# A change to a kernel

A Trainium2 kernel in raw Bass. Each change is traced through the code before it is run; then its result is given, and at the end why.

## The inputs

From the reference program:

~~~python
D_MODEL = 1024
BATCH = 1
SEQ = 256
DEPTH = 2
DEC_BATCH = 8
DEC_SEQ = 1
PAST_LEN = 2048
PAGE_SIZE = 128
N_RET_LAYERS = (DEPTH + 1) // 2
N_HG_LAYERS = DEPTH // 2
RET_HEADS = 4
RET_DK = D_MODEL // RET_HEADS
RET_DV = 2 * D_MODEL // RET_HEADS
RET_QK = RET_HEADS * RET_DK
RET_V = RET_HEADS * RET_DV
HG_EXPAND = 128
HG_HEADS = D_MODEL // HG_EXPAND
HG_DK = HG_EXPAND
HG_DV = D_MODEL // HG_HEADS
HG_W = HG_HEADS * HG_DK
D_FF = 2816
N_EXPERTS = 8
TOP_K = 2
D_FF_EXPERT = 3584
CHUNK = 64
ROPE_THETA = 10000.0
NORM_EPS = 1e-6
GN_EPS = 1e-5
kernel_name = "retnet_hgrn2_hybrid_moe_step"
F32 = jnp.float32
_drawn_inputs = setup_inputs
def setup_inputs(seed: int = 0) -> dict:
    key = jax.random.key(seed)
    ks = jax.random.split(key, 24)
    nrm = lambda k, shape, s: jax.random.normal(k, shape, F32) * s
    d = D_MODEL
    return {
        "x_prompt": nrm(ks[0], (BATCH, SEQ, d), 1.0),
        "x_sample": nrm(ks[1], (DEC_BATCH, DEC_SEQ, d), 1.0),
        "state_retention": nrm(ks[2], (N_RET_LAYERS, DEC_BATCH, RET_HEADS, RET_DK, RET_DV), 0.1),
        "state_hgrn": nrm(ks[3], (N_HG_LAYERS, DEC_BATCH, HG_HEADS, HG_DK, HG_DV), 0.5),
        "norm_mix_g": 1.0 + nrm(ks[4], (DEPTH, d), 0.02),
        "norm_ffn_g": 1.0 + nrm(ks[5], (DEPTH, d), 0.02),
        "final_norm_g": 1.0 + nrm(ks[6], (d,), 0.02),
        "ret_w_in": nrm(ks[7], (N_RET_LAYERS, d, 2 * RET_QK + 2 * RET_V), d ** -0.5),
        "ret_gn_g": 1.0 + nrm(ks[8], (N_RET_LAYERS, RET_V), 0.02),
        "ret_w_out": nrm(ks[9], (N_RET_LAYERS, RET_V, d), RET_V ** -0.5),
        "hg_w_in": nrm(ks[10], (N_HG_LAYERS, d, 4 * HG_W), d ** -0.5),
        "hg_lb_param": 1.0 + nrm(ks[11], (DEPTH, HG_W), 0.1),
        "hg_norm_g": 1.0 + nrm(ks[12], (N_HG_LAYERS, HG_HEADS * HG_DV), 0.02),
        "hg_w_out": nrm(ks[13], (N_HG_LAYERS, HG_HEADS * HG_DV, d), (HG_HEADS * HG_DV) ** -0.5),
        "ffn_w_gate": nrm(ks[14], (N_RET_LAYERS, d, D_FF), d ** -0.5),
        "ffn_w_up": nrm(ks[15], (N_RET_LAYERS, d, D_FF), d ** -0.5),
        "ffn_w_down": nrm(ks[16], (N_RET_LAYERS, D_FF, d), D_FF ** -0.5),
        "moe_router": nrm(ks[17], (N_HG_LAYERS, d, N_EXPERTS), d ** -0.5),
        "moe_w_gate": nrm(ks[18], (N_HG_LAYERS, N_EXPERTS, d, D_FF_EXPERT), d ** -0.5),
        "moe_w_up": nrm(ks[19], (N_HG_LAYERS, N_EXPERTS, d, D_FF_EXPERT), d ** -0.5),
        "moe_w_down": nrm(ks[20], (N_HG_LAYERS, N_EXPERTS, D_FF_EXPERT, d), D_FF_EXPERT ** -0.5),
    }
def setup_inputs(seed=0):
    import zlib
    import numpy as np
    out = dict(_drawn_inputs(seed))
    spreads = {}
    factors = {}
    for name, (base, spread) in spreads.items():
        noise = np.random.default_rng([zlib.crc32(name.encode()), seed]).standard_normal(out[name].shape)
        drawn = base * np.exp(spread * noise) if base else spread * noise
        out[name] = __import__('jax').numpy.asarray(drawn.astype(out[name].dtype))
    for name, factor in factors.items():
        out[name] = (out[name] * factor).astype(out[name].dtype)
    return out
~~~

## The kernel

This version passes the check below. Parts that the changes do not touch are left out, as marked.

~~~python
from contextlib import ExitStack
import numpy as np
import concourse.bass as bass
from concourse import mybir
ALU = mybir.AluOpType
ACT = mybir.ActivationFunctionType
F32 = mybir.dt.float32
F32R = mybir.dt.float32r
I32 = mybir.dt.int32
U32 = mybir.dt.uint32
AX = mybir.AxisListType
P = 128
D = 1024
KD = D // P
NP_ = 256
NS = 8
NT = NP_ + NS
PAST = 2048
RH, RDK, RDV = 4, 256, 512
HH = 8
FF = 2816
FT = FF // P
NE, FE = 8, 3584
C = 96
ROUNDS = -(-NT // C)
CHUNK = 64
NEPS, GEPS = 1e-6, 1e-5
PIECE = 4096
RING = 7
DRING = 5
FPL = 4
UNITS = 4
EXPERT = (("g", 0, 0), ("g", 0, 1), ("u", 0, 0), ("u", 0, 1), ("g", 1, 0), ("g", 1, 1), ("u", 1, 0), ("u", 1, 1),
          ("d", 0, 0), ("d", 0, 1), ("g", 2, 0), ("g", 2, 1), ("u", 2, 0), ("u", 2, 1), ("d", 1, 0), ("d", 1, 1),
          ("g", 3, 0), ("u", 3, 0), ("d", 2, 0), ("d", 2, 1), ("d", 3, 0))
EP = len(EXPERT)
HALF = PIECE // 2
NHALF = 2 * EP
HSLOTS = 3
AHEAD = 2
CONST = {}
_at = 0
for _n, _w in (("ident", P), ("mean_d", P), ("eps", 2),
               ("cos", NT), ("sin", NT), ("dmask", RH * 256), ("dout", 2 * RH), ("mean_gn", P), ("ones", P), ("col_gn", 64), ("col_hg", 64), ("rowsel", 8 * P),
               ("ltri", P), ("slot", C), ("exp8", 8), ("valid", 3), ("reset", NP_), ("lvl", 7 * P)):
    CONST[_n] = (_at, _at + _w)
    _at += _w
NCONST = _at
FIRST = CONST["cos"][0]
def constants():
    c = np.zeros((P, NCONST), np.float32)
    def put(name, v):
        a, b = CONST[name]
        c[:v.shape[0], a:b] = v.reshape(v.shape[0], -1)
    f = np.float32
    half = RDK // 2
    inv = np.power(f(10000.0), -np.arange(half, dtype=f) / f(half)).astype(f)
    pos = np.concatenate([np.arange(NP_), PAST + np.zeros(NS)]).astype(f)
    ang = (pos[None, :] * inv[:, None]).astype(f)
    put("cos", np.cos(ang))
    put("sin", np.sin(ang))
    lg = np.log1p(-np.exp2(-5.0 - np.arange(RH)))
    s, t = np.arange(P)[:, None], np.arange(P)[None, :]
    scale = RDK ** -0.5
    dm = np.zeros((P, RH, 2, P))
# ... lines 66 to 73 left out
    put("dout", do.astype(f))
    put("ident", np.eye(P, dtype=f))
    put("mean_d", np.full((P, P), 1.0 / D, f))
    put("mean_gn", np.full((P, P), 1.0 / RDV, f))
    put("ones", np.ones((P, P), f))
    put("col_gn", np.broadcast_to(np.eye(8) / RDV, (P, 8, 8)).astype(f))
    put("col_hg", np.broadcast_to(np.eye(8) / P, (P, 8, 8)).astype(f))
    put("rowsel", np.broadcast_to(np.eye(8)[:, :, None], (8, 8, P)).astype(f))
    put("ltri", (s < t).astype(f))
    put("slot", np.broadcast_to(np.arange(C), (P, C)).astype(f))
    put("exp8", np.broadcast_to(np.arange(8), (P, 8)).astype(f))
    va = np.ones((P, 3), f)
# ... lines 86 to 89 left out
    for l in range(7):
        m = 1 << l
        lv[:, l] = (s // (2 * m) == t // (2 * m)) & (s % (2 * m) < m) & (t % (2 * m) >= m)
    put("lvl", lv)
    put("eps", np.broadcast_to(np.array([NEPS, GEPS]), (P, 2)).astype(f))
    return c
GAMMA = [float(np.float32(1.0 - 2.0 ** (-5 - h))) for h in range(RH)]
VEC = {"mix": 0, "ffn": 16, "gn": 32, "hgn": 48, "lb": 56}
NVEC = 72
RWI_ORDER = (0, 2, 4, 5, 1, 3, 6, 7, 8, 9, 10, 11)
QK_TILES = [[2 * h, 2 * h + 1, 8 + 2 * h, 9 + 2 * h] for h in range(RH)]
UNIT_START, UNIT_LAG = 9, 2
def units_after(tile):
    return [u for u in range(NS * RH) if UNIT_START + u * 11 // 10 == tile]
def fills():
    order = []
    add = order.append
# ... lines 107 to 112 left out
    def tile(kind, i):
        nonlocal n
        add(((kind, i), n % 4))
        n += 1
    m = 0
    def ret_tile(kind, i):
        nonlocal m
        add(((kind, i), m % 3))
        m += 1
# ... lines 122 to 182 left out
    for j in range(12):
        add((("tok", j), j % 6))
    add((("lg", 0), 6))
    add((("rk", 0), 7))
    count = [0] * 8
    out = {}
# ... lines 189 to 193 left out
def hybrid_step(nc, ins, outs):
    FILL, BANKS = fills()
    with ExitStack() as ctx:
        def sb(name, shape, dt=F32, scope=ctx):
            return scope.enter_context(nc.sbuf_tensor(name, shape, dt))
        def sem(name):
            return ctx.enter_context(nc.semaphore(name))
        cst = sb("cst", [P, NCONST])
        vec = sb("vec", [P, NVEC])
        lbt = sb("lbt", [P, 8, 8])
# ... lines 204 to 221 left out
        hide_parts = sb("hide_parts", [P, 2 * 8 * C], F32R)
        earena = sb("expert_arena", [P, 9776])
        ps = ctx.enter_context(nc.psum_tensor("ps", [P, 8, 512], F32))
        def piece(s):
            return ring[:, s * PIECE:(s + 1) * PIECE]
        def cc(name):
            a, b = CONST[name]
            return cst[:, a:b]
        ident, ones = cc("ident"), cc("ones")
        cos, sin = cc("cos"), cc("sin")
        dmask = cc("dmask").rearrange("p (h t) -> p h t", h=RH)
        dout = cc("dout").rearrange("p (s h) -> p s h", s=2)
        col_gn = cc("col_gn").rearrange("p (h m) -> p h m", h=8)
        col_hg = cc("col_hg").rearrange("p (h m) -> p h m", h=8)
        rowsel = cc("rowsel").rearrange("p (h m) -> p h m", h=8)
        lvl = cc("lvl").bitcast(I32).rearrange("p (l m) -> p l m", l=7)
        eps_n, eps_g = cc("eps")[:, 0:1], cc("eps")[:, 1:2]
        def part(tensor, a, *shape):
            n = int(np.prod(shape))
            v = tensor[:, a:a + n]
            if len(shape) == 2:
                return v.rearrange("p (a b) -> p a b", a=shape[0])
            if len(shape) == 3:
                return v.rearrange("p (a b c) -> p a b c", a=shape[0], b=shape[1])
            return v
# ... lines 247 to 291 left out
        fsmp = part(small, 64, 8, 8)
        tots = part(small, 128, 4, 8)
        x_tok = part(earena, 0, 3, D)
        h_tok = part(earena, 3072, 3, D)
        gsel = part(earena, 6144, 3, C)
        act_g = part(earena, 6432, D)
        hide = part(earena, 7456, D)
        frees_at = 9264
        gfin = cst[:, CONST["dmask"][0]:CONST["dmask"][1]]
        y_out = cst[:, CONST["rowsel"][0]:CONST["rowsel"][1]]
        xe_hi = part(xe_parts, 0, 8, C)
        xe_lo = part(xe_parts, 8 * C, 8, C)
        hide_hi = part(hide_parts, 0, 8, C)
        hide_lo = part(hide_parts, 8 * C, 8, C)
        RB = frees_at
        w_rt = part(earena, RB, 8, 8)
        lg = part(earena, RB + 64, 3, 8)
        prb = part(earena, RB + 88, 3, 8)
        m8 = part(earena, RB + 112, 3, 8)
        ix = earena[:, RB + 136:RB + 160].bitcast(U32).rearrange("p (a b) -> p a b", a=3)
        ixf = part(earena, RB + 160, 3, 8)
        oa = part(earena, RB + 184, 3, 8)
        ob = part(earena, RB + 208, 3, 8)
        mm_ = part(earena, RB + 232, 3, 8)
        rk = part(earena, RB + 256, 4, 8)
        r1 = part(earena, RB + 288, 3, 8)
        reff = part(earena, RB + 312, 3, ROUNDS * 8 + 8)
        wab = part(earena, RB + 440, 3, 4)
        va = part(earena, RB + 452, 2, 3)
        vt = part(earena, RB + 458, 2, 3)
        rowf = part(earena, RB + 464, 2, 3)
        rowi = earena[:, RB + 470:RB + 476].bitcast(U32).rearrange("p (a b) -> p a b", a=2)
        nrf = part(earena, RB + 476, 4)
        nri = earena[:, RB + 480:RB + 481].bitcast(I32)
        red3 = part(earena, RB + 484, 3)
        fsum = part(earena, RB + 488, 3)
        frs = part(earena, RB + 492, 3)
        ya = part(ring, 0, 3, D)
        yb = part(ring, 3072, 3, D)
        yf = part(ring, 6144, 3, D)
        ysq = part(ring, 9216, D)
        v_scr = nc.dram_tensor("v_scr", (NS, 2048), F32)
        i_scr = nc.dram_tensor("i_scr", (NS, D), F32)
        y_scr = nc.dram_tensor("y_scr", ((ROUNDS * NE + 1) * C, D), F32)
        s_x = sem("tokens_loaded")
        s_c = sem("constants_loaded")
        s_c2 = sem("further_constants_loaded")
        s_v = sem("vectors_loaded")
        bank_full = [sem(f"bank_full{b}") for b in range(8)]
        bank_free = [sem(f"bank_free{b}") for b in range(8)]
        arrived = [sem(f"piece_arrived{s}") for s in range(DRING)]
        moe_arrived = [sem(f"expert_piece_arrived{s}") for s in range(RING)]
        lb_in = sem("bound_shifted")
# ... lines 345 to 382 left out
        hu_new = sem("hunit_updated")
        hu_pe = sem("hunit_multiplied")
        hu_out = [sem(f"hunit_stored{j}") for j in range(2)]
        rt_in = sem("router_loaded")
        e_ok = sem("softmax_exp")
        mask_ok = sem("choice_ready")
        route_ok = sem("rounds_ready")
        rows_ok = sem("output_rows_ready")
        sel_ok = sem("selection_ready")
        xg_full = sem("gathered")
        xe_hi_ok = sem("expert_x_high")
        xe_ok = sem("expert_x_low")
        gate_ok = sem("expert_silu_ready")
        hide_ok = sem("expert_hidden_ready")
        t_full = sem("expert_hidden_turned")
        hide_hi_ok = sem("expert_hidden_high")
        hide_lo_ok = sem("expert_hidden_low")
        w_hi_ok = sem("expert_weights_high_ready")
        w_lo_ok = sem("expert_weights_low_ready")
# ... lines 402 to 412 left out
        def bank(name, parts=P):
            return ps[0:parts, FILL[name][0], :]
        def filled(eng, name):
            b, k = FILL[name]
            eng.wait_ge(bank_full[b], k + 1)
        def frees(ins, name):
            ins.then_inc(bank_free[FILL[name][0]], 1)
        def freed(eng, name):
            b, k = FILL[name]
            eng.wait_ge(bank_free[b], k + 1)
# ... lines 423 to 440 left out
        HG_ORDER = (1, 2, 0, 3)
# ... lines 442 to 447 left out
        NDENSE = len(dense)
# ... lines 449 to 471 left out
        NB = len(blocks)
        def block_raw(n):
            _, p_, off, nk, col, k0, k1, _ = blocks[n]
            v = piece(where[p_])[:, off:off + nk * 256].rearrange("p (k n) -> p k n", k=nk)
            return v[:, k0:k1, col:col + P]
        def block_part(tensor, n):
            _, _, _, _, _, k0, k1, _ = blocks[n]
            return tensor[:, n % FPL, 0:P * (k1 - k0)].rearrange("p (k n) -> p k n", k=k1 - k0)
        def block_closes(n):
            kind, _ = blocks[n][0]
            return kind != "fd" or blocks[n][6] + blocks[n][7] == FT
        moe_g = ins["moe_w_gate"][0].rearrange("e (k p) n -> p e k n", p=P)
        moe_u = ins["moe_w_up"][0].rearrange("e (k p) n -> p e k n", p=P)
        def moe_source(e, kind, c, z):
            if kind == "d":
                rows = ins["moe_w_down"][0][bass.ds(e, 1), D * c:min(D * c + D, FE), :]
                return rows.rearrange("e (p j) n -> p e (j n)", p=P)[:, :, PIECE * z:PIECE * z + PIECE]
            w = moe_g if kind == "g" else moe_u
            if c < 3:
                return w[:, bass.ds(e, 1), 4 * z:4 * z + 4, D * c:D * c + D]
            return w[:, bass.ds(e, 1), :, 3 * D:FE]
        def moe_dest(kind, c, t):
            v = piece(t % RING)
            if kind == "d":
                return v.rearrange("p (e n) -> p e n", e=1)
            return v.rearrange("p (e k n) -> p e k n", e=1, k=4 if c < 3 else 8)
        def half_raw(g):
            a = (g // 2 % RING) * PIECE + (g % 2) * HALF
            return ring[:, a:a + HALF]
        def half_lo(g):
            a = (g % 2) * HALF
            return ring_lo[g // 2 % RING][:, a:a + HALF]
        def half_hi(g):
            a = (g % HSLOTS) * HALF
            return w_hi_mem[:, a:a + HALF]
        def last_half(kind, c):
            return 2 * max(t for t, (k, c_, _) in enumerate(EXPERT) if (k, c_) == (kind, c)) + 1
        AFTER_G = {last_half("g", c) + AHEAD: c for c in range(4)}
        AFTER_U = {last_half("u", c) + AHEAD: c for c in range(4)}
        AFTER_T = {last_half("g", c + 1) + AHEAD: c for c in range(3)}
        AFTER_T3 = last_half("d", 2) - 2 + AHEAD
        AFTER_XB = last_half("d", 2) + AHEAD
        T_BANKS = 7
        def turned(c, z):
            return 2 * c + z + 1
        def bank_t(z):
            return ps[:, 6 + z, 0:4 * C].rearrange("p (a s) -> p a s", a=4)
        ret_in = ins["state_retention"][0].rearrange("b h (k p) e -> b h p k e", p=P)
        ret_out = outs["ret_s"][0].rearrange("b h (k p) e -> b h p k e", p=P)
        ret_pout = outs["ret_p"][0, 0].rearrange("h (k p) e -> h p k e", p=P)
        hg_in = ins["state_hgrn"][0].rearrange("b h d e -> b d h e")
        hg_out = outs["hg_s"][0].rearrange("b h d e -> b d h e")
        hg_pout = outs["hg_p"][0, 0].rearrange("h d e -> d h e")
        block = ctx.enter_context(nc.Block())
        V_STORES = (16, 48, 64, 96)
        def unit_of(u):
            return u % NS, u // NS
        @block.sync
        def _(sp):
            sp.wait_ge(s_x, 32)
            sp.wait_ge(s_c, 16)
            for n, (name, loads) in enumerate(dense):
                if n >= DRING:
                    filled(sp, last_tile[dense[n - DRING][0]])
                for src, k, w, off in loads:
                    dst = piece(n % DRING)[:, off:off + k * w].rearrange("p (k n) -> p k n", k=k)
                    sp.dma_start(dst, src).then_inc(arrived[n % DRING], 16)
                if n == 0:
                    sp.dma_start(cst[:, FIRST:], ins["consts"][:, FIRST:]).then_inc(s_c2, 16)
            def reused(e, t):
                prev = t - RING
                if prev < 0:
                    e, prev = e - 1, prev + EP
                sp.wait_ge(w_used, e * NHALF + (2 * prev + 2 + HSLOTS))
            def load_piece(e, t):
                kind, c, z = EXPERT[t]
                sp.dma_start(moe_dest(kind, c, t), moe_source(e, kind, c, z)).then_inc(moe_arrived[t % RING], 16)
            for t in range(EP):
                if t < DRING:
                    filled(sp, last_tile[dense[NDENSE - DRING + t][0]])
                elif t < RING:
                    filled(sp, ("hrs", 7))
                    sp.wait_ge(hs_store, 16)
                    freed(sp, ("kt", 3))
                    for j in range(2):
                        sp.wait_ge(hu_out[j], 16 * (NS // 2))
                else:
                    reused(0, t)
                load_piece(0, t)
            def expert(e, i):
                for t in range(EP):
                    reused(i, t)
                    load_piece(e, t)
            with sp.Fori(1, NE) as e:
                expert(e, e)
            sp.wait_ge(route_ok, 1)
            rounds = sp.value_load(nri[0:1, 0:1], min_val=1, max_val=ROUNDS)
            with sp.If(rounds > 1):
                with sp.Fori(1, rounds) as r:
                    with sp.Fori(0, NE) as e:
                        expert(e, r * NE + e)
        @block.gpsimd
        def _(pool):
            def load_state(u):
                b, h = unit_of(u)
                j = u % UNITS
                if u >= UNITS:
                    w = u - UNITS
                    pool.wait_ge(unit_pe, w + 1)
                    pool.wait_ge(unit_out[j], 16 * (u // UNITS))
                pool.dma_start(unit[:, j, 0:1024].rearrange("p (k e) -> p k e", k=2), ret_in[b, h])\
                    .then_inc(unit_s[j], 16)
# ... lines 584 to 605 left out
                        .then_inc(unit_out[w % UNITS], 16)
            filled(pool, ("so", 0))
            for h in range(UNITS):
                pool.wait_ge(unit_out[h], 16 * NS)
            pool.wait_ge(s_store[0], 32)
            pool.wait_ge(s_store[1], 32)
            filled(pool, ("fd", 7))
            nc.gpsimd.memset(hunit[1][:, 1, :], 0.0).then_inc(zero_ok, 1)
            pool.wait_ge(zero_ok, 1)
            nz = (ROUNDS - 1) * NE * C // P
            pool.dma_start(y_scr[(NE + 1) * C:, :].rearrange("(t p) d -> p t d", p=P),
                           hunit[1][:, 1:2, :].to_broadcast([P, nz, D])).then_inc(zero_stored, 16)
            def load_h(b):
                if b >= 2:
                    pool.wait_ge(hu_pe, b - 1)
                    pool.wait_ge(hu_out[b % 2], 16 * (b // 2))
                pool.dma_start(hunit[b % 2][:, 0, :].rearrange("p (h e) -> p h e", h=8), hg_in[b])\
                    .then_inc(hu_in[b % 2], 16)
            load_h(0)
            load_h(1)
# ... lines 626 to 631 left out
            def link(i):
                steps[0] += 1
                i.then_inc(pool_step, 1)
                pool.wait_ge(pool_step, steps[0])
            def load_i(b):
                pool.dma_start(hunit[b % 2][:, 1, :], i_scr[b, :].partition_broadcast(P)).then_inc(hu_i[b % 2], 16)
# ... lines 638 to 640 left out
            G = nc.gpsimd
            for b in range(NS):
                S = hunit[b % 2][:, 0, :].rearrange("p (h e) -> p h e", h=8)
                I = hunit[b % 2][:, 1, :].rearrange("p (h e) -> p h e", h=8)
# ... lines 645 to 647 left out
                link(G.tensor_tensor(I, I, hk[:, :, NP_ + b:NP_ + b + 1].to_broadcast([P, 8, P]), ALU.mult))
                if 1 <= b < NS - 1:
                    load_h(b + 1)
                G.tensor_tensor(S, S, I, ALU.add).then_inc(hu_new, 1)
                pool.wait_ge(hu_new, b + 1)
                pool.dma_start(hg_out[b], hunit[b % 2][:, 0, :].rearrange("p (h e) -> p h e", h=8))\
                    .then_inc(hu_out[b % 2], 16)
                if b + 2 < NS:
                    load_i(b + 2)
            pool.wait_ge(all_stored, 1)
            pool.wait_ge(rows_ok, 1)
            for t in range(3):
                m = P if t < 2 else NS
                for w, dst in enumerate((ya, yb)):
                    pool.indirect_dma_start(dst[0:m, t, :], None, y_scr[:, :],
                                            bass.IndirectOffsetOnAxis(ap=rowi[0:m, w, t:t + 1], axis=0))\
                        .then_inc(ya_in[t], 16)
        @block.scalar
        def _(act):
            A = nc.scalar
            steps = [0]
            def link(i):
                steps[0] += 1
                i.then_inc(act_step, 1)
                act.wait_ge(act_step, steps[0])
            act.dma_start(x_in[:, 0:2, :], ins["x_prompt"][0].rearrange("(t p) d -> p t d", p=P)).then_inc(s_x, 16)
            act.dma_start(x_in[0:NS, 2, :], ins["x_sample"].rearrange("b s d -> (b s) d")).then_inc(s_x, 16)
            act.dma_start(cst[:, 0:FIRST], ins["consts"][:, 0:FIRST]).then_inc(s_c, 16)
            for src, r, n in ((ins["norm_mix_g"].rearrange("l (k p) -> (l k) p", p=P), VEC["mix"], 16),
                              (ins["norm_ffn_g"].rearrange("l (k p) -> (l k) p", p=P), VEC["ffn"], 16),
# ... lines 678 to 681 left out
            def norm(n):
                for hf_ in range(2):
                    if n:
                        freed(act, (("wo", "fd", "hw")[n - 1], 4 * hf_ + 3))
                        filled(act, (("wo", "fd", "hw")[n - 1], 7))
                    else:
                        for j in range(5):
                            freed(act, ("xt", j))
                    A.activation(hT[:, 4 * hf_:4 * hf_ + 4, :], xT[:, 4 * hf_:4 * hf_ + 4, :], ACT.Square)\
                        .then_inc(squares, 1)
                filled(act, ("ms", n))
                frees(A.activation(std[:, :], bank(("ms", n))[:, 0:NT], ACT.Sqrt, bias=eps_n), ("ms", n))
# ... lines 694 to 739 left out
            def high_part(n):
                act.wait_ge(arrived[where[blocks[n][1]]], need[blocks[n][1]])
                if n >= FPL:
                    if block_closes(n - FPL):
                        filled(act, blocks[n - FPL][0])
                    else:
                        act.wait_ge(fw_used, sum(not block_closes(m) for m in range(n - FPL + 1)))
                A.copy(block_part(fw_hi, n), block_raw(n)).then_inc(fw_hi_ok, 1)
# ... lines 748 to 830 left out
            def high(i, g):
                t = g // 2
                if g % 2 == 0:
                    act.wait_ge(moe_arrived[t % RING], i * (16 * (EP // RING)) + 16 * (t // RING + 1))
                act.wait_ge(w_used, i * NHALF + (g + 1))
                A.copy(half_hi(g), half_raw(g)).then_inc(w_hi_ok, 1)
            def x_high(i, z):
                act.wait_ge(xg_full, i * 2 + (z + 1))
                A.copy(xe_hi[:, 4 * z:4 * z + 4, :], bank_t(1 - z)).then_inc(xe_hi_ok, 1)
            def hidden_high(i, c, z):
                act.wait_ge(t_full, i * T_BANKS + turned(c, z))
                A.copy(hide_hi[:, 4 * z:4 * z + 4, :], bank_t(z)).then_inc(hide_hi_ok, 1)
            for z in range(2):
                x_high(0, z)
            def store_y(i):
                act.wait_ge(w_used, i * NHALF + HSLOTS)
                act.wait_ge(y_store, i * 16 + 16)
                A.copy(y_out[0:C, :], ps[0:C, 4:6, :].rearrange("p a n -> p (a n)")).then_inc(y_free, 1)
                act.wait_ge(y_free, i + 1)
                act.dma_start(y_scr[bass.ds(i * C, C), :], y_out[0:C, :]).then_inc(y_store, 16)
            with act.Fori(0, rounds) as r:
                with act.Fori(0, NE) as e:
# ... lines 853 to 872 left out
            store_y(rounds * NE)
            act.wait_ge(y_store, rounds * (16 * NE) + 32)
            A.copy(frs[:, 0:1], red3[:, 0:1]).then_inc(all_stored, 1)
            for t in range(3):
# ... lines 877 to 895 left out
        def _(dve):
            V = nc.vector
            steps = [0]
            def link(i):
                steps[0] += 1
                i.then_inc(dve_step, 1)
                dve.wait_ge(dve_step, steps[0])
# ... lines 903 to 926 left out
            def norm(n, gain):
                freed(dve, ("ms", n))
                link(V.reciprocal(rstd[:, :], std[:, :]))
                filled(dve, ("ms", n))
                for k in range(KD):
                    V.scalar_tensor_tensor(out=hT[:, k, :], in0=xT[:, k, :], scalar=vec[:, gain + k:gain + k + 1],
                                           in1=rstd[:, :], op0=ALU.mult, op1=ALU.mult).then_inc(h_ready, 1)
            def residual(kind):
                for i in range(8):
                    filled(dve, (kind, i))
                    frees(V.tensor_tensor(xT[:, i, :], xT[:, i, :], bank((kind, i))[:, 0:NT], ALU.add), (kind, i))
                freed(dve, (kind, 7))
# ... lines 939 to 956 left out
            def v_rows(i):
                filled(dve, ("vtr", i))
                s = bank(("vtr", i))
                V.tensor_copy(v_tok[:, :, P * i:P * i + P], s[:, 0:256].rearrange("p (a e) -> p a e", a=2))
                if i >= 8 and i % 4 == 0:
                    dve.wait_ge(v_stored, V_STORES[i // 4 - 2])
                parts_ = v_smp[i // 4 % 2]
                rows, o = parts_[(i % 4) * len(parts_) // 4]
                e = P * (i % 4) - o
                frees(V.tensor_copy(rows[:, e:e + P], s[0:NS, 256:384]), ("vtr", i))
            def update(u):
                b, h = unit_of(u)
                j = u % UNITS
                S = unit[:, j, 0:1024]
                dve.wait_ge(unit_s[j], 16 * (u // UNITS + 1))
                link(V.tensor_scalar(S, S, GAMMA[h], None, ALU.mult))
                dve.wait_ge(unit_v[j], 16 * (u // UNITS + 1))
                for k in range(2):
                    i = V.scalar_tensor_tensor(out=S[:, 512 * k:512 * k + 512], in0=unit[:, j, 1024:1536],
                                               scalar=ksmp[:, 2 * h + k, b:b + 1], in1=S[:, 512 * k:512 * k + 512],
                                               op0=ALU.mult, op1=ALU.add)
                i.then_inc(unit_new, 1)
# ... lines 979 to 1026 left out
            def low_part(n):
                dve.wait_ge(fw_hi_ok, n + 1)
                V.tensor_tensor(block_part(fw_lo, n), block_raw(n), block_part(fw_hi, n).bitcast(F32), ALU.subtract)\
                    .then_inc(fw_lo_ok, 1)
# ... lines 1031 to 1074 left out
            T = [bch[:, :, c, CHUNK - 1] for c in range(4)]
# ... lines 1076 to 1078 left out
            def reader(l):
                return ("lv", l + 1, 3) if l <= 6 else ("cr", 1)
            def exponents(l):
                if l >= 2:
                    filled(dve, reader(l - 2))
                L = lev[l % 2]
# ... lines 1085 to 1109 left out
            def operands(l):
                dve.wait_ge(lev_exp, l + 1)
                L = lev[l % 2]
# ... lines 1113 to 1119 left out
                else:
                    L = L.rearrange("p (h t) -> p h t", h=8)
                    i = V.tensor_tensor(L, L, hk[:, :, 0:NP_], ALU.mult)
                i.then_inc(lev_x, 1)
            def choose(l):
                if l:
                    freed(dve, ("lv", l - 1, 3))
                for j in range(4):
                    filled(dve, ("lv", l, j))
                    src = bank(("lv", l, j)).rearrange("p (a t) -> p a t", a=4)
                    dst = att[:, 2 * j:2 * j + 2, :, :].rearrange("p h a t -> p (h a) t")
                    if l == 0:
                        i = V.tensor_tensor(dst, src, ident.unsqueeze(1).to_broadcast([P, 4, P]), ALU.mult)
                    else:
                        i = V.copy_predicated(dst, lvl[:, l - 1, :].unsqueeze(1).to_broadcast([P, 4, P]), src)
                    frees(i, ("lv", l, j))
            for h in range(UNITS):
# ... lines 1137 to 1171 left out
            norm(3, VEC["ffn"] + 8)
            V.memset(h_tok[:, 2, :], 0.0).then_inc(pad_ok, 1)
            link(V.memset(lg, 0.0))
            filled(dve, ("lg", 0))
# ... lines 1176 to 1190 left out
            link(V.tensor_copy(ixf, ix))
            valid = cc("valid")
            for t in range(3):
                V.tensor_scalar(oa[:, t, :], cc("exp8"), ixf[:, t, 0:1], valid[:, t:t + 1], ALU.is_equal, ALU.mult)
                i = V.tensor_scalar(ob[:, t, :], cc("exp8"), ixf[:, t, 1:2], valid[:, t:t + 1], ALU.is_equal, ALU.mult)
            link(i)
            V.tensor_tensor(mm_, oa, ob, ALU.add).then_inc(mask_ok, 1)
            link(V.tensor_tensor(wab[:, :, 2], m8[:, :, 0], m8[:, :, 1], ALU.add))
            link(V.reciprocal(wab[:, :, 3], wab[:, :, 2]))
            V.tensor_tensor(wab[:, :, 0], m8[:, :, 0], wab[:, :, 3], ALU.mult)
            V.tensor_tensor(wab[:, :, 1], m8[:, :, 1], wab[:, :, 3], ALU.mult)
            filled(dve, ("rk", 0))
            frees(V.tensor_copy(rk, bank(("rk", 0))[:, 0:32].rearrange("p (a e) -> p a e", a=4)), ("rk", 0))
            freed(dve, ("rk", 0))
            def select(i):
                for t in range(3):
                    s = V.tensor_scalar(gsel[:, t, :], cc("slot"), reff[:, t, bass.ds(i, 1)], None, ALU.is_equal)
                s.then_inc(sel_ok, 1)
            dve.wait_ge(mask_ok, 1)
            link(V.memset(reff, -1.0))
            for r in range(ROUNDS):
                link(V.tensor_scalar(r1, rk[:, 0:3, :], 1.0 - r * C, None, ALU.add))
                link(V.tensor_tensor(r1, r1, mm_, ALU.mult))
                link(V.tensor_scalar(reff[:, :, 8 * r:8 * r + 8], r1, -1.0, None, ALU.add))
            link(V.reduce_max(nrf[:, 0:1], rk[:, 3, :], AX.X))
            link(V.memset(nrf[:, 1:2], 1.0))
            for r in range(1, ROUNDS):
                link(V.tensor_scalar(nrf[:, 2:3], nrf[:, 0:1], float(r * C), None, ALU.is_gt))
                link(V.tensor_tensor(nrf[:, 1:2], nrf[:, 1:2], nrf[:, 2:3], ALU.add))
            V.tensor_copy(nri, nrf[:, 1:2]).then_inc(route_ok, 1)
            dve.sem_inc(hide_ok, 1)
            select(0)
            for w, o in enumerate((oa, ob)):
                link(V.tensor_tensor(r1, rk[:, 0:3, :], o, ALU.mult))
                link(V.reduce_sum(va[:, w, :], r1, AX.X))
                link(V.tensor_scalar(rowf[:, w, :], ixf[:, :, w], float(C), float(C), ALU.mult, ALU.add))
                link(V.tensor_tensor(rowf[:, w, :], rowf[:, w, :], va[:, w, :], ALU.add))
                for r in range(1, ROUNDS):
                    link(V.tensor_scalar(vt[:, w, :], va[:, w, :], float(r * C), float((NE - 1) * C), ALU.is_ge,
                                         ALU.mult))
                    link(V.tensor_tensor(rowf[:, w, :], rowf[:, w, :], vt[:, w, :], ALU.add))
            V.tensor_copy(rowi, rowf).then_inc(rows_ok, 1)
            dve.wait_ge(route_ok, 1)
            rounds = dve.value_load(nri[0:1, 0:1], min_val=1, max_val=ROUNDS)
            def x_low(i, z):
                dve.wait_ge(xe_hi_ok, i * 2 + (z + 1))
                V.tensor_tensor(xe_lo[:, 4 * z:4 * z + 4, :], bank_t(1 - z), xe_hi[:, 4 * z:4 * z + 4, :].bitcast(F32),
                                ALU.subtract).then_inc(xe_ok, 1)
            def hidden_low(i, c, z):
                dve.wait_ge(hide_hi_ok, i * T_BANKS + turned(c, z))
                V.tensor_tensor(hide_lo[:, 4 * z:4 * z + 4, :], bank_t(z),
                                hide_hi[:, 4 * z:4 * z + 4, :].bitcast(F32), ALU.subtract).then_inc(hide_lo_ok, 1)
            for z in range(2):
                x_low(0, z)
            with dve.Fori(0, rounds) as r:
                with dve.Fori(0, NE) as e:
                    i = r * NE + e
                    select(i + 1)
                    for g in range(NHALF):
                        dve.wait_ge(w_hi_ok, i * NHALF + (g + 1))
                        V.tensor_tensor(half_lo(g), half_raw(g), half_hi(g).bitcast(F32), ALU.subtract)\
                            .then_inc(w_lo_ok, 1)
                        if g in AFTER_U:
                            c = AFTER_U[g]
                            w = D if c < 3 else 512
                            dve.wait_ge(gate_ok, i * 4 + (c + 1))
                            dve.wait_ge(w_used, i * NHALF + (last_half("u", c) + 1 + HSLOTS))
                            V.tensor_tensor(hide[0:C, 0:w], act_g[0:C, 0:w],
                                            ps[0:C, 2:4, :].rearrange("p a n -> p (a n)")[:, 0:w], ALU.mult)\
                                .then_inc(hide_ok, 1)
                        if g in AFTER_T:
# ... lines 1262 to 1268 left out
            for t in range(4):
# ... lines 1270 to 1276 left out
                if t:
# ... lines 1278 to 1281 left out
                    V.scalar_tensor_tensor(out=yf[0:m, z, :], in0=yf[0:m, z, :], scalar=frs[0:m, z:z + 1],
                                           in1=gfin[0:m, :], op0=ALU.mult, op1=ALU.mult).then_inc(fin_ok, 1)
        @block.tensor
        def _(pe):
            def claim(name):
                b, k = FILL[name]
                if k:
                    pe.wait_ge(bank_free[b], k)
            def close(ins, name):
                ins.then_inc(bank_full[FILL[name][0]], 1)
            def mm(out, lhsT, rhs, first=True, last=True):
                return nc.tensor.matmul(out, lhsT, rhs, start=first, stop=last)
            pe.wait_ge(s_c, 16)
            pe.wait_ge(s_x, 32)
            for j in range(4):
                claim(("xt", j))
                for a in range(4):
                    k = 4 * (j % 2) + a
                    i = nc.tensor.transpose(bank(("xt", j))[:, P * a:P * a + P], x_in[:, j // 2, P * k:P * k + P], ident)
                close(i, ("xt", j))
            for k in range(KD):
                i = nc.tensor.transpose(bank(("xt", 4))[:, NS * k:NS * k + NS], x_in[0:NS, 2, P * k:P * k + P],
                                        ident[0:NS, 0:NS])
            close(i, ("xt", 4))
            pe.wait_ge(s_v, 80)
            close(nc.tensor.transpose(bank(("xt", 5))[:, 0:NVEC], vrow[0:NVEC, :], ident[0:NVEC, 0:NVEC]), ("xt", 5))
            def mean_square(n):
                claim(("ms", n))
                for k in range(KD):
                    if k % 4 == 0:
                        pe.wait_ge(squares, 2 * n + k // 4 + 1)
                    i = mm(bank(("ms", n))[:, 0:NT], cc("mean_d"), hT[:, k, :], k == 0, k == KD - 1)
                close(i, ("ms", n))
            def arrive(name):
                pe.wait_ge(arrived[where[name]], need[name])
            def project(name, w, n_norm=None):
                claim(name)
                for k in range(KD):
                    if n_norm is not None:
                        pe.wait_ge(h_ready, 8 * n_norm + k + 1)
                    i = mm(bank(name)[:, 0:NT], w[:, k, :], hT[:, k, :], k == 0, k == KD - 1)
                close(i, name)
            def pview(name, k, off=0, n=None):
                w = (n or PIECE // k) * k
                return piece(where[name])[:, off:off + w].rearrange("p (k n) -> p k n", k=k)
            def to_tokens(kind, src, dst):
                freed(pe, src)
                claim(dst)
                o = bank(dst)
                for a in range(2):
                    nc.tensor.transpose(o[:, P * a:P * a + P], kind[:, P * a:P * a + P], ident)
                close(nc.tensor.transpose(o[0:NS, 256:384], kind[:, NP_:NT], ident), dst)
            mean_square(0)
            def attention(h):
# ... lines 1336 to 1343 left out
                for st in range(2):
                    for k in range(2):
                        i = nc.tensor.transpose(bank(("kdt", h))[:, 256 * st + P * k:256 * st + P * k + P],
                                                kT[:, 2 * h + k, P * st:P * st + P], ident)
                close(i, ("kdt", h))
                freed(pe, ("sc", h))
# ... lines 1350 to 1378 left out
            def sample_units(tile_):
                for u in units_after(tile_ - UNIT_LAG):
                    sample_unit(u)
# ... lines 1382 to 1467 left out
            for a, kind in enumerate(("hf", "hi", "hq")):
                for i in range(8):
                    p_ = ("hwi", 2 * a + i // 4)
                    if i % 4 == 0:
                        arrive(p_)
                    project((kind, i), pview(p_, 8)[:, :, P * (i % 4):P * (i % 4) + P], 2 if a + i == 0 else None)
                    if kind == "hi" and i:
                        to_tokens(itmp[:, (i - 1) % 2, :], ("hi", i - 1), ("itr", i - 1))
# ... lines 1476 to 1480 left out
            for l in range(8):
                if l:
                    pe.wait_ge(lev_x, l)
                for j in range(4):
                    name = ("lv", l, j)
                    claim(name)
                    for a in range(4):
                        h, t = 2 * j + a // 2, a % 2
                        if l:
                            L = lev[(l - 1) % 2].rearrange("p (h t) -> p h t", h=8)
# ... lines 1491 to 1508 left out
            L = lev[1].rearrange("p (h t) -> p h t", h=8)
# ... lines 1510 to 1516 left out
            L = lev[0].rearrange("p (n t) -> p n t", t=P)
            for j in range(4):
                claim(("kt", j))
                for a in range(4):
                    i = nc.tensor.transpose(bank(("kt", j))[:, P * a:P * a + P], L[:, 4 * j + a, :], ident)
                close(i, ("kt", j))
            freed(pe, ("itr", 7))
# ... lines 1524 to 1568 left out
            for j in range(12):
                src, t, q = (xT, j // 2, j % 2) if j < 6 else (hT, (j - 6) // 2, j % 2)
                m = P if t < 2 else NS
                claim(("tok", j))
                for a in range(4):
                    i = nc.tensor.transpose(bank(("tok", j))[0:m, P * a:P * a + P], src[:, 4 * q + a, P * t:P * t + m],
                                            ident)
                close(i, ("tok", j))
            pe.wait_ge(rt_in, 32)
            claim(("lg", 0))
# ... lines 1579 to 1583 left out
            pe.wait_ge(mask_ok, 1)
            claim(("rk", 0))
            for t in range(4):
                for s in range(min(t + 1, 3)):
                    i = mm(bank(("rk", 0))[:, 8 * t:8 * t + 8], cc("ltri") if s == t else ones, mm_[:, s, :],
                           s == 0, s == min(t, 2))
            close(i, ("rk", 0))
            for j in range(6, 12):
                freed(pe, ("tok", j))
            freed(pe, ("rk", 0))
            pe.wait_ge(route_ok, 1)
            rounds = pe.value_load(nri[0:1, 0:1], min_val=1, max_val=ROUNDS)
            pe.sem_inc(w_used, HSLOTS)
            def gather(i, z):
                if z == 0:
                    pe.wait_ge(sel_ok, i + 1)
                for k in range(4 * z, 4 * z + 4):
                    for t in range(3):
                        j = mm(ps[:, 7 - z, C * (k % 4):C * (k % 4) + C], h_tok[:, t, P * k:P * k + P], gsel[:, t, :],
                               t == 0, t == 2)
                j.then_inc(xg_full, 1)
            for z in range(2):
                gather(0, z)
            with pe.Fori(0, rounds) as r:
                with pe.Fori(0, NE) as e:
                    n = r * NE + e
                    def turn(c, z):
                        pe.wait_ge(hide_ok, n * 4 + (c + 2))
                        w = 8 if c < 3 else 4
                        columns = hide[0:C, 0:P * w].rearrange("s (p j) -> s j p", j=w)
                        for a in range(4):
                            j = nc.tensor.transpose(ps[:, 6 + z, C * a:C * a + C], columns[:, 4 * z + a, :],
                                                    ident[0:C, 0:C])
                        j.then_inc(t_full, 1)
                    def multiply(g):
                        kind, c, z = EXPERT[g // 2]
                        if kind == "d":
                            rows = [(4 * z + 2 * (g % 2) + a, a, q) for a in range(2) for q in range(2)]
                            outs_ = [ps[0:C, 4 + q, :] for _, _, q in rows]
                            x_hi, x_lo = hide_hi, hide_lo
                            first, last = c == 0 and z == 0 and g % 2 == 0, c == 3 and g % 2 == 1
                        elif c < 3:
                            rows = [(4 * z + 2 * (g % 2) + a, a, q) for a in range(2) for q in range(2)]
                            outs_ = [ps[0:C, (0 if kind == "g" else 2) + q, :] for _, _, q in rows]
                            x_hi, x_lo = xe_hi, xe_lo
                            first, last = z == 0 and g % 2 == 0, z == 1 and g % 2 == 1
                        else:
                            rows = [(4 * (g % 2) + a, a // 2, a % 2) for a in range(4)]
                            outs_ = [ps[0:C, 0 if kind == "g" else 2, :] for _ in rows]
                            x_hi, x_lo = xe_hi, xe_lo
                            first, last = g % 2 == 0, g % 2 == 1
# ... lines 1635 to 1646 left out
                    for g in range(NHALF):
# ... lines 1648 to 1652 left out
                                pe.wait_ge(y_free, n + 1)
                            pe.wait_ge(hide_lo_ok, n * T_BANKS + min(2 * c + 2, T_BANKS))
                        i = multiply(g)
                        i.then_inc(w_used, 1)
                        if g in (last_half("g", 1), last_half("g", 2), last_half("g", 3)):
                            for z in range(2):
                                turn(c - 1, z)
                        if g == last_half("d", 2) - 2:
                            turn(3, 0)
                            gather(n + 1, 0)
                        if g == last_half("d", 2):
                            pe.wait_ge(hide_lo_ok, n * T_BANKS + T_BANKS)
                            gather(n + 1, 1)
INPUTS = ["x_prompt", "x_sample", "state_retention", "state_hgrn", "norm_mix_g", "norm_ffn_g", "final_norm_g",
          "ret_w_in", "ret_gn_g", "ret_w_out", "hg_w_in", "hg_lb_param", "hg_norm_g", "hg_w_out", "ffn_w_gate",
          "ffn_w_up", "ffn_w_down", "moe_router", "moe_w_gate", "moe_w_up", "moe_w_down"]
OUTPUTS = [("y_p", (1, NP_, D)), ("y_s", (NS, 1, D)), ("ret_p", (1, 1, RH, RDK, RDV)),
           ("ret_s", (1, NS, RH, RDK, RDV)), ("hg_p", (1, 1, HH, P, P)), ("hg_s", (1, NS, HH, P, P))]
def kernel(**inputs):
    import concourse.bacc as bacc
    from concourse.bass_utils import run_bass_kernel_spmd
    nc = bacc.Bacc("TRN2", target_bir_lowering=False, num_devices=1)
    arrays = {name: np.ascontiguousarray(inputs[name]) for name in INPUTS}
    arrays["consts"] = constants()
    ins = {n: nc.dram_tensor("in_" + n, a.shape, mybir.dt.from_np(a.dtype), kind="ExternalInput").ap()
           for n, a in arrays.items()}
    outs = {n: nc.dram_tensor("out_" + n, s, F32, kind="ExternalOutput").ap() for n, s in OUTPUTS}
    hybrid_step(nc, ins, outs)
    r = run_bass_kernel_spmd(nc, [{"in_" + n: a for n, a in arrays.items()}], core_ids=[0])
    return tuple(r.results[0]["out_" + n] for n, _ in OUTPUTS)
~~~

## The check

Each version is built for the chip and then run in the instruction-level simulator with its race detector on. The run must end, and the outputs must be finite and agree with the reference within bounds. A version can fail by a data race, a semaphore race, a deadlock, NaN or inf, wrong values, a read of memory that it has not written, or a refusal by the build. The simulator fills memory that was never written with NaN and refuses most reads of bytes that still belong to an earlier tile.

## Change 1, to the kernel above

~~~diff
--- before.py
+++ after.py
@@ -23,6 +23,7 @@
 NE, FE = 8, 3584
 C = 96
 ROUNDS = -(-NT // C)
+YROWS = -(-(ROUNDS * NE + 2) * C // P) * P
 CHUNK = 64
 NEPS, GEPS = 1e-6, 1e-5
 PIECE = 4096
@@ -298,6 +299,7 @@
         hide = part(earena, 7456, D)
         frees_at = 9264
         gfin = cst[:, CONST["dmask"][0]:CONST["dmask"][1]]
+        x_row = cst[:, CONST["lvl"][0] - 128:CONST["lvl"][1]]
         y_out = cst[:, CONST["rowsel"][0]:CONST["rowsel"][1]]
         xe_hi = part(xe_parts, 0, 8, C)
         xe_lo = part(xe_parts, 8 * C, 8, C)
@@ -315,7 +317,7 @@
         mm_ = part(earena, RB + 232, 3, 8)
         rk = part(earena, RB + 256, 4, 8)
         r1 = part(earena, RB + 288, 3, 8)
-        reff = part(earena, RB + 312, 3, ROUNDS * 8 + 8)
+        reff = part(earena, RB + 312, 3)
         wab = part(earena, RB + 440, 3, 4)
         va = part(earena, RB + 452, 2, 3)
         vt = part(earena, RB + 458, 2, 3)
@@ -332,7 +334,7 @@
         ysq = part(ring, 9216, D)
         v_scr = nc.dram_tensor("v_scr", (NS, 2048), F32)
         i_scr = nc.dram_tensor("i_scr", (NS, D), F32)
-        y_scr = nc.dram_tensor("y_scr", ((ROUNDS * NE + 1) * C, D), F32)
+        y_scr = nc.dram_tensor("y_scr", (YROWS, D), F32)
         s_x = sem("tokens_loaded")
         s_c = sem("constants_loaded")
         s_c2 = sem("further_constants_loaded")
@@ -389,6 +391,8 @@
         route_ok = sem("rounds_ready")
         rows_ok = sem("output_rows_ready")
         sel_ok = sem("selection_ready")
+        x_scattered = sem("x_rows_scattered")
+        x_row_in = sem("expert_x_rows_in")
         xg_full = sem("gathered")
         xe_hi_ok = sem("expert_x_high")
         xe_ok = sem("expert_x_low")
@@ -512,6 +516,7 @@
         AFTER_T3 = last_half("d", 2) - 2 + AHEAD
         AFTER_XB = last_half("d", 2) + AHEAD
         T_BANKS = 7
+        X_AT = 9
         def turned(c, z):
             return 2 * c + z + 1
         def bank_t(z):
@@ -546,7 +551,12 @@
             def load_piece(e, t):
                 kind, c, z = EXPERT[t]
                 sp.dma_start(moe_dest(kind, c, t), moe_source(e, kind, c, z)).then_inc(moe_arrived[t % RING], 16)
+            def load_rows(i):
+                sp.dma_start(x_row[0:C, :], y_scr[bass.ds(i * C, C), :]).then_inc(x_row_in, 16)
             for t in range(EP):
+                if t == X_AT:
+                    sp.wait_ge(x_scattered, 96)
+                    load_rows(2)
                 if t < DRING:
                     filled(sp, last_tile[dense[NDENSE - DRING + t][0]])
                 elif t < RING:
@@ -560,6 +570,9 @@
                 load_piece(0, t)
             def expert(e, i):
                 for t in range(EP):
+                    if t == X_AT:
+                        sp.wait_ge(xg_full, i * 2 + 2)
+                        load_rows(i + 2)
                     reused(i, t)
                     load_piece(e, t)
             with sp.Fori(1, NE) as e:
@@ -612,8 +625,8 @@
             filled(pool, ("fd", 7))
             nc.gpsimd.memset(hunit[1][:, 1, :], 0.0).then_inc(zero_ok, 1)
             pool.wait_ge(zero_ok, 1)
-            nz = (ROUNDS - 1) * NE * C // P
-            pool.dma_start(y_scr[(NE + 1) * C:, :].rearrange("(t p) d -> p t d", p=P),
+            nz = YROWS // P
+            pool.dma_start(y_scr[:, :].rearrange("(t p) d -> p t d", p=P),
                            hunit[1][:, 1:2, :].to_broadcast([P, nz, D])).then_inc(zero_stored, 16)
             def load_h(b):
                 if b >= 2:
@@ -654,8 +667,15 @@
                     .then_inc(hu_out[b % 2], 16)
                 if b + 2 < NS:
                     load_i(b + 2)
+            for j in range(6, 12):
+                freed(pool, ("tok", j))
+            pool.wait_ge(rows_ok, 1)
+            for t in range(3):
+                m = P if t < 2 else NS
+                for w in range(2):
+                    pool.indirect_dma_start(y_scr[:, :], bass.IndirectOffsetOnAxis(ap=rowi[0:m, w, t:t + 1], axis=0),
+                                            h_tok[0:m, t, :], None).then_inc(x_scattered, 16)
             pool.wait_ge(all_stored, 1)
-            pool.wait_ge(rows_ok, 1)
             for t in range(3):
                 m = P if t < 2 else NS
                 for w, dst in enumerate((ya, yb)):
@@ -1202,16 +1222,13 @@
             filled(dve, ("rk", 0))
             frees(V.tensor_copy(rk, bank(("rk", 0))[:, 0:32].rearrange("p (a e) -> p a e", a=4)), ("rk", 0))
             freed(dve, ("rk", 0))
-            def select(i):
-                for t in range(3):
-                    s = V.tensor_scalar(gsel[:, t, :], cc("slot"), reff[:, t, bass.ds(i, 1)], None, ALU.is_equal)
-                s.then_inc(sel_ok, 1)
             dve.wait_ge(mask_ok, 1)
-            link(V.memset(reff, -1.0))
-            for r in range(ROUNDS):
-                link(V.tensor_scalar(r1, rk[:, 0:3, :], 1.0 - r * C, None, ALU.add))
-                link(V.tensor_tensor(r1, r1, mm_, ALU.mult))
-                link(V.tensor_scalar(reff[:, :, 8 * r:8 * r + 8], r1, -1.0, None, ALU.add))
+            link(V.tensor_scalar(reff, rk[:, 0:3, 0], 1.0, None, ALU.add))
+            link(V.tensor_tensor(reff, reff, mm_[:, :, 0], ALU.mult))
+            link(V.tensor_scalar(reff, reff, -1.0, None, ALU.add))
+            for t in range(3):
+                j = V.tensor_scalar(gsel[:, t, :], cc("slot"), reff[:, t:t + 1], None, ALU.is_equal)
+            j.then_inc(sel_ok, 1)
             link(V.reduce_max(nrf[:, 0:1], rk[:, 3, :], AX.X))
             link(V.memset(nrf[:, 1:2], 1.0))
             for r in range(1, ROUNDS):
@@ -1219,7 +1236,6 @@
                 link(V.tensor_tensor(nrf[:, 1:2], nrf[:, 1:2], nrf[:, 2:3], ALU.add))
             V.tensor_copy(nri, nrf[:, 1:2]).then_inc(route_ok, 1)
             dve.sem_inc(hide_ok, 1)
-            select(0)
             for w, o in enumerate((oa, ob)):
                 link(V.tensor_tensor(r1, rk[:, 0:3, :], o, ALU.mult))
                 link(V.reduce_sum(va[:, w, :], r1, AX.X))
@@ -1245,7 +1261,6 @@
             with dve.Fori(0, rounds) as r:
                 with dve.Fori(0, NE) as e:
                     i = r * NE + e
-                    select(i + 1)
                     for g in range(NHALF):
                         dve.wait_ge(w_hi_ok, i * NHALF + (g + 1))
                         V.tensor_tensor(half_lo(g), half_raw(g), half_hi(g).bitcast(F32), ALU.subtract)\
@@ -1594,16 +1609,18 @@
             pe.wait_ge(route_ok, 1)
             rounds = pe.value_load(nri[0:1, 0:1], min_val=1, max_val=ROUNDS)
             pe.sem_inc(w_used, HSLOTS)
-            def gather(i, z):
-                if z == 0:
-                    pe.wait_ge(sel_ok, i + 1)
+            pe.wait_ge(sel_ok, 1)
+            for z in range(2):
                 for k in range(4 * z, 4 * z + 4):
                     for t in range(3):
                         j = mm(ps[:, 7 - z, C * (k % 4):C * (k % 4) + C], h_tok[:, t, P * k:P * k + P], gsel[:, t, :],
                                t == 0, t == 2)
                 j.then_inc(xg_full, 1)
-            for z in range(2):
-                gather(0, z)
+            def turn_rows(z):
+                for k in range(4 * z, 4 * z + 4):
+                    j = nc.tensor.transpose(ps[:, 7 - z, C * (k % 4):C * (k % 4) + C], x_row[0:C, P * k:P * k + P],
+                                            ident[0:C, 0:C])
+                j.then_inc(xg_full, 1)
             with pe.Fori(0, rounds) as r:
                 with pe.Fori(0, NE) as e:
                     n = r * NE + e
@@ -1659,10 +1676,11 @@
                                 turn(c - 1, z)
                         if g == last_half("d", 2) - 2:
                             turn(3, 0)
-                            gather(n + 1, 0)
+                            pe.wait_ge(x_row_in, n * 16 + 16)
+                            turn_rows(0)
                         if g == last_half("d", 2):
                             pe.wait_ge(hide_lo_ok, n * T_BANKS + T_BANKS)
-                            gather(n + 1, 1)
+                            turn_rows(1)
 INPUTS = ["x_prompt", "x_sample", "state_retention", "state_hgrn", "norm_mix_g", "norm_ffn_g", "final_norm_g",
           "ret_w_in", "ret_gn_g", "ret_w_out", "hg_w_in", "hg_lb_param", "hg_norm_g", "hg_w_out", "ffn_w_gate",
           "ffn_w_up", "ffn_w_down", "moe_router", "moe_w_gate", "moe_w_up", "moe_w_down"]
~~~

### Trace

**1. The diff, hunk by hunk.**
- `YROWS` is new and sizes `y_scr`.
- `x_row` is a new view of `cst`, from 128 columns before `lvl` to the end of `lvl`.
- `reff` shrinks to `[P, 3]`.
- `y_scr` gets `YROWS` rows.
- `x_scattered` and `x_row_in` are new semaphores, and `X_AT = 9` is new.
- On sync, `load_rows` runs before piece 9 of each expert, after `x_scattered` 96 (expert 0) or `xg_full` `i*2+2`.
- On gpsimd, the zero store covers all of `y_scr`, six indirect scatters write `h_tok` rows into it, and the `rows_ok` wait moves up.
- On vector, `select` goes and one `gsel` is built for expert 0.
- On tensor, the one-hot gather stays only for expert 0, and `turn_rows` transposes `x_row` into banks 7 and 6 for later experts.

**2. Sizes and rows.** `ROUNDS` = ceil(264/96) = 3. (3·8+2)·96 = 2496, rounded up to 2560, so `nz` = 20 and the `(t p)` split is exact. `rowi` is `ixf*C + C + rank`, plus 672 for each round passed, so expert index n = r·8+e has its rows at (n+1)·96. The largest is 24·96+95 = 2399. The last `load_rows` has i = 23 and reads rows 2400 to 2495. Everything lies in bounds.

**3. Does each expert get its own rows?** Before the loop the PE gathers expert 0. In trip n = 0 it transposes what `load_rows(2)` brought: rows 192 to 287, expert 1's. In a middle trip n = 10, `load_rows(12)` reads row 1152 = (11+1)·96, expert index 11. In trip 23 the zero rows are loaded and never multiplied. The numbers agree.

**4. Expert 0's selection.** `reff` is `(rk+1)*mm_-1` for column 0, on three `[P,3]` operands of matching shape. An unrouted token gives −1, and ranks of 96 or more match none of slots 0 to 95. `rk` is complete by `freed(dve, ("rk", 0))`, `mm_` by the `mask_ok` wait, and each `reff` step by `link`. The last `gsel` write increments `sel_ok`, and the PE waits for 1. Nothing later reads the removed columns of `reff` in printed code.

**5. Are the new `cst` bytes dead?** The constants end with `valid` 3, `reset` 256, `lvl` 896. So `x_row` takes the second half of `reset` plus `lvl`, 1024 columns, leaving `valid`, `slot` and `exp8` intact. `gfin` (dmask) and `y_out` (rowsel) lie elsewhere. `choose` reads `lvl` on vector before norm 3 and routing, and the first `load_rows` follows `x_scattered`, which follows `rows_ok` from that same engine. The readers of `reset` are in omitted lines; its name and its width `NP_` fit the earlier recurrent layer, and no printed late line names it.

**6. Scatter operands.** `h_tok` is written by evacuations of `tok` 6 to 11. Pool now executes `freed(pool, ("tok", j))` for those six, and `rows_ok` covers `rowi`. For t = 2 only `NS` = 8 rows are sent. The Trainium skill's DMA page warns that repeated destination indices within one indirect DMA lose writers. Within one w and t, two tokens either choose different experts or hold different ranks of one expert, so rows differ. Across w a token's two experts differ. The six DMAs share one semaphore, and the only wait is for the full total 6·16 = 96.

**7. Can the zero store land after the scatter?** Both go through the Pool queue, and the same page says the queue does not order them. The wait on `zero_stored` is not in a printed line. However, `load_i(1)` overwrites `hunit[1][:, 1, :]`, the zero store's source, so the passing version likely already waits for that store's completion before `load_i(1)`. The scatters come after pool's update of b = 1, which needs `load_i(1)`. That dependency likely puts zeros first.

**8. `store_y(0)` against the widened zero store.** Rows 0 to 95 were previously outside the zero fill. `store_y(0)` runs in the expert loop, after `route_ok` set `rounds`. Routing needs norm 3, hence the HGRN output, whose sample part multiplies the updated `hunit` states of all b. Those updates follow `load_i(1)`. The chain therefore likely orders the zeros before that store.

**9. `store_y` against scatter and loads.** `store_y(1)` writes rows 96 to 191, where expert 0's x was scattered. It waits `w_used` 42+3 = 45. With the initial 3, that is all 42 halves of expert 0, including pieces 9 to 20, which sync issued only after `x_scattered` 96. `store_y(2)` writes rows 192 to 287, read by `load_rows(2)`: the PE waited `x_row_in` 16 in trip 0, well before `w_used` 87. `store_y(0)` touches rows that no scatter addresses.

**10. Reuse of `x_row`.** At i = 1 sync waits `xg_full` 4: two from the first gather and two from trip 0's `turn_rows`, so the transposes have finished reading. The PE then waits `x_row_in` 32 in trip 1. At i = 8 the wait is 18 = 2+8·2, reached after trip 7. Each load is ordered after the previous count was consumed, so no two increments mix.

**11. Could piece 9 stall for ever?** The scatter needs `rows_ok`, which vector reaches before its expert loop, and pool's HGRN work, on which routing itself depends. Neither needs piece 9. For i ≥ 1, `xg_full` `2i+2` comes from trip i−1 at g = 39, which needs pieces 0 to 19 of that expert, already issued, and a load issued at its own piece 9. No cycle forms.

**12. PSUM banks and the transpose.** `turn_rows(0)` writes bank 7 where the old gather did, after `turn(3, 0)`; `turn_rows(1)` writes bank 6 after `hide_lo_ok` reaches 7 for the trip. The dropped `sel_ok` wait guarded only `gsel`. The operand is fp32 `[96,128]` with `ident[0:C, 0:C]`, output `[128,96]`, four in 384 columns of a 512-column bank. Unused slots carry stored zeros, so no NaN enters.

**13. Weighing.** No fault was found. The riskiest new access is the scatter into a `y_scr` that is also zero-filled, loaded and later overwritten with results. Its consumers close with `sp.wait_ge(x_scattered, 96)`; its order behind the zeros rests on the reuse of `hunit[1]`, whose exact wait is omitted. Detector granularity for indirect writes remains a small doubt. The forecast is that the version should pass.

Verdict before the run: it passes the check (chance of passing: 86 in 100).

### Result

The version passed the check. It also gave the right result on a Trainium2 chip.

## Why change 1 passed

A near version produced NaN or inf:

~~~text
NonfiniteError: x_scr has 28672 nan elements, 29.166666666666668%
~~~

From that version to this one:

~~~diff
--- before.py
+++ after.py
@@ -24,4 +24,5 @@
 C = 96
 ROUNDS = -(-NT // C)
+YROWS = -(-(ROUNDS * NE + 2) * C // P) * P
 CHUNK = 64
 NEPS, GEPS = 1e-6, 1e-5
@@ -334,6 +335,5 @@
         v_scr = nc.dram_tensor("v_scr", (NS, 2048), F32)
         i_scr = nc.dram_tensor("i_scr", (NS, D), F32)
-        x_scr = nc.dram_tensor("x_scr", ((ROUNDS * NE + 2) * C, D), F32)
-        y_scr = nc.dram_tensor("y_scr", ((ROUNDS * NE + 1) * C, D), F32)
+        y_scr = nc.dram_tensor("y_scr", (YROWS, D), F32)
         s_x = sem("tokens_loaded")
         s_c = sem("constants_loaded")
@@ -553,5 +553,5 @@
                 sp.dma_start(moe_dest(kind, c, t), moe_source(e, kind, c, z)).then_inc(moe_arrived[t % RING], 16)
             def load_rows(i):
-                sp.dma_start(x_row[0:C, :], x_scr[bass.ds(i * C, C), :]).then_inc(x_row_in, 16)
+                sp.dma_start(x_row[0:C, :], y_scr[bass.ds(i * C, C), :]).then_inc(x_row_in, 16)
             for t in range(EP):
                 if t == X_AT:
@@ -626,6 +626,6 @@
             nc.gpsimd.memset(hunit[1][:, 1, :], 0.0).then_inc(zero_ok, 1)
             pool.wait_ge(zero_ok, 1)
-            nz = (ROUNDS - 1) * NE * C // P
-            pool.dma_start(y_scr[(NE + 1) * C:, :].rearrange("(t p) d -> p t d", p=P),
+            nz = YROWS // P
+            pool.dma_start(y_scr[:, :].rearrange("(t p) d -> p t d", p=P),
                            hunit[1][:, 1:2, :].to_broadcast([P, nz, D])).then_inc(zero_stored, 16)
             def load_h(b):
@@ -674,5 +674,5 @@
                 m = P if t < 2 else NS
                 for w in range(2):
-                    pool.indirect_dma_start(x_scr[:, :], bass.IndirectOffsetOnAxis(ap=rowi[0:m, w, t:t + 1], axis=0),
+                    pool.indirect_dma_start(y_scr[:, :], bass.IndirectOffsetOnAxis(ap=rowi[0:m, w, t:t + 1], axis=0),
                                             h_tok[0:m, t, :], None).then_inc(x_scattered, 16)
             pool.wait_ge(all_stored, 1)
~~~

The riskiest place is `load_rows`. It always copies a full block of `C` = 96 rows, while the scatter writes only as many rows as tokens were routed to that expert in that round. The old one-hot matmul gave zeros in empty slots; a row copy needs someone to have written them.

The near version scattered into `x_scr`, which no printed line filled first. Its message counts 28672 = 28·1024 NaN elements, and 29.1667% makes the total 98304 = 96·1024: one loaded block with 28 unwritten rows and 68 written. The likely reader is `load_rows(2)`, the first one; the message does not name the block.

This version uses `y_scr` for both. The zero store covers `y_scr[:, :]`, with `nz = YROWS // P` = 2560/128 = 20, so every row is finite before a scatter overwrites some. That also covers rows 2400 to 2495, which `load_rows(25)` reads when three rounds run. `sp.wait_ge(x_scattered, 96)` orders six scatters of 16 before the first load. The later `store_y(i + 1)` writes over expert i's rows only after `w_used` shows that expert i is done.

The deciding rule, that never-written memory holds NaN, comes from the check's description and the message.

The trace in hindsight. Step 12 decided it: "Unused slots carry stored zeros, so no NaN enters", with step 2's whole-tensor fill of 20·128 = 2560 rows and step 9's wait for 96 behind it. Steps 5, 7 and 8 leaned on left-out lines: the readers of `reset`, the wait on `zero_stored`, the place of `store_y(0)`; they were inferences from buffer reuse and data flow. The pass settles step 13's doubt about the detector and indirect writes for this run. Trips for later rounds depend on the routed counts, and which of them ran is not shown.

To carry over. When a one-hot gather is replaced by scattering rows to scratch memory and copying fixed-size blocks back, check that the rows no token fills are written first, and that this fill is ordered before the scatter.
